# Transformer layers with two attention branches, a state-space branch and gated FFN

A Trainium2 kernel in Tile, and a series of changes to it. Each change is traced through the code, then its result is given.

Each layer normalises x into `hth` and `htl`, projects it with weights split into a high and a low F32R part, and runs two attention branches and a state-space branch before a gated merge and a feed-forward part. Weight chunks arrive over the sync queue into `raw`; the scalar and vector engines split them, PE accumulates three products per weight block in PSUM, and the result is evacuated to SBUF. The state-space branch passes `u_d`, `k_d` and `y_d` through DRAM tiles so that reloads can change the layout, and holds its output in the DRAM tiles `oc_d` until `ssm_split`. SBUF tiles share slots by tag, among them 9 for `acc`, 10 for `tmp` and 20 for `qkv`. Tile derives the semaphores from the tile accesses and gives a slot out again once every access to its earlier tile is done.

## The inputs

The reference program's inputs, by name, type and shape:

~~~text
x: float32 [1, 512, 1024]
positions: int32 [1, 512]
attn_norm_g: float32 [2, 1024]
w_in: float32 [2, 1024, 9728]
b_gate: float32 [2, 3072]
qn_a: float32 [2, 64]
kn_a: float32 [2, 64]
lam_q1: float32 [2, 64]
lam_k1: float32 [2, 64]
lam_q2: float32 [2, 64]
lam_k2: float32 [2, 64]
subln_g: float32 [2, 128]
w_br_a: float32 [2, 512, 1024]
qn_b: float32 [2, 128]
kn_b: float32 [2, 128]
w_br_b: float32 [2, 512, 1024]
ssm_a_re: float32 [2, 32, 64]
ssm_a_im: float32 [2, 32, 64]
ssm_log_dt: float32 [2, 32]
ssm_b_re: float32 [2, 32, 64, 16]
ssm_b_im: float32 [2, 32, 64, 16]
ssm_c_re: float32 [2, 32, 16, 64]
ssm_c_im: float32 [2, 32, 16, 64]
ssm_d: float32 [2, 512]
w_glu: float32 [2, 512, 512]
b_glu: float32 [2, 512]
w_br_c: float32 [2, 512, 1024]
w_out: float32 [2, 1024, 1024]
ffn_norm_g: float32 [2, 1024]
w_up: float32 [2, 1024, 5632]
conv_w: float32 [2, 3, 2816]
conv_b: float32 [2, 2816]
w_down: float32 [2, 2816, 1024]
~~~

## The kernel

This version passes the check below. Parts that the changes do not touch are left out, as marked.

~~~python
import math
from contextlib import ExitStack
import numpy as np
import concourse.bass as bass
import concourse.tile as tile
from concourse import mybir
from concourse.masks import make_identity
F32 = mybir.dt.float32
F32R = mybir.dt.float32r
BF16 = mybir.dt.bfloat16
I32 = mybir.dt.int32
AF = mybir.ActivationFunctionType
ALU = mybir.AluOpType
AX = mybir.AxisListType.X
MUL, ADD, SUB, MAX, MIN = ALU.mult, ALU.add, ALU.subtract, ALU.max, ALU.min
S, D = 512, 1024
DFF = 2816
NF = DFF // 128
EPS = 1e-6
THETA = 500000.0
COL_A, COL_B, COL_U, COL_G = 0, 1536, 6144, 6656
CHUNKS_PER_LAYER = 162
MAGIC = 1.5 * 2.0**23
NEG = -1.0e30
UPERM = np.arange(512).reshape(4, 8, 16).transpose(0, 2, 1).reshape(512)
PK_BG, PK_GT, PK_SUB, PK_CW, PK_CB, PK_D, PK_BGLU, PK_N = 0, 24, 28, 29, 95, 117, 121, 125
BUFS = dict(raw=3, whi=5, wlo=5, qkv=20, acc=9, tmp=10, brh=1, brl=1, ct=1, gn=1)
class Net:
    def __init__(self, ctx, tc, io, out, depth, dbg=None):
        self.tc, self.nc, self.io, self.out, self.depth = tc, tc.nc, io, out, depth
        self.dbg = dbg or {}
        self.sb = ctx.enter_context(tc.tile_pool(name="sb", bufs=1))
        self.ps = ctx.enter_context(tc.tile_pool(name="ps", bufs=1, space=bass.MemoryType.PSUM))
        self.dr = ctx.enter_context(tc.tile_pool(name="dr", bufs=1, space=bass.MemoryType.DRAM))
        self.V, self.A, self.G, self.PE = tc.nc.vector, tc.nc.scalar, tc.nc.gpsimd, tc.nc.tensor
        self.specs = []
        self.dq = tc.nc.sync
        self.n = 0
    def nm(self, s):
        self.n += 1
        return f"{s}_{self.n}"
    def slot(self, tag, name, shape=(128, 512), dt=F32):
        return self.sb.tile(list(shape), dt, tag=tag, bufs=BUFS[tag], name=self.nm(name))
    def const(self, name, shape, dt=F32):
        return self.sb.tile(list(shape), dt, tag=name, bufs=1, name=self.nm(name))
    def small(self, name, cols, bufs=4, dt=F32):
        return self.sb.tile([128, cols], dt, tag=f"sm_{name}", bufs=bufs, name=self.nm(name))
    def psum(self, tag, shape=(128, 512)):
        b = {"acc": 3, "tp": 2, "s": 2, "o": 1}[tag]
        return self.ps.tile(list(shape), F32, tag=tag, bufs=b, name=self.nm(f"p{tag}"))
    def chunk(self, *spec):
        i = len(self.specs)
        self.specs.append(spec)
        raw = self.slot("raw", "raw", (128, 1024))
        self.nc.sync.dma_start(raw, self.io["wpk"][i])
        hi = self.slot("whi", "whi", (128, 1024), F32R)
        lo = self.slot("wlo", "wlo", (128, 1024), F32R)
        self.A.copy(hi, raw)
        self.V.tensor_tensor(lo, raw, hi.bitcast(F32), op=SUB)
        return hi, lo
    def slab(self, w, l, k0, nk, c0):
        ks = []
        for k in range(0, nk, 2):
            hi, lo = self.chunk("n", w, l, (k0 + k) * 128, c0)
            for s in range(2):
                ks.append((hi[:, s * 512 : s * 512 + 512], lo[:, s * 512 : s * 512 + 512]))
        return ks
    def mm3(self, out, pairs):
        n = len(pairs)
        for i, ((ah, al), (bh, bl)) in enumerate(pairs):
            self.PE.matmul(out, lhsT=ah, rhs=bh, start=i == 0, stop=False)
            self.PE.matmul(out, lhsT=ah, rhs=bl, start=False, stop=False)
            self.PE.matmul(out, lhsT=al, rhs=bh, start=False, stop=i == n - 1)
    def transpose4(self, src):
        tp = self.psum("tp")
        for b in range(4):
            self.PE.transpose(tp[:, b * 128 : b * 128 + 128], src[:, b * 128 : b * 128 + 128], self.ident)
        return tp
    def exp_acc(self, out, x, cols):
        V = self.V
# ... lines 81 to 98 left out
    def sincos(self, sin, cos, x, cols):
        V = self.V
# ... lines 101 to 124 left out
    def setup(self):
# ... lines 126 to 135 left out
        V.tensor_copy(self.masks, mk[:, :384].rearrange("p (m q) -> p m q", m=3))
        self.pk = self.const("pk", [128, L, PK_N])
        nc.gpsimd.dma_start(self.pk, io["pk"][:, :L, :])
        cst = self.const("cst", [128, 26])
        nc.gpsimd.dma_start(cst, io["cst"])
        self.hb = self.const("hb", [128, L, 28])
        V.tensor_scalar(self.hb[:, :, :24], self.pk[:, :, PK_BG : PK_BG + 24], 0.5, None, op0=MUL)
        V.tensor_scalar(self.hb[:, :, 24:], self.pk[:, :, PK_BGLU : PK_BGLU + 4], 0.5, None, op0=MUL)
        self.gt = self.const("gt", [128, L, 4])
        for l in range(L):
            V.tensor_tensor(self.gt[:, l, :], self.pk[:, l, PK_GT : PK_GT + 4], cst[:, 22:26], op=MUL)
        self.nang = nang = 32 + 128 + 16 * L
        posi = self.small("posi", 8, 1, I32)
# ... lines 149 to 157 left out
        V.tensor_tensor(ang[:, 32:160].rearrange("p (t f) -> p t f", t=8), posf.unsqueeze(2).broadcast_to([128, 8, 16]),
                        frq.unsqueeze(1).broadcast_to([128, 8, 16]), op=MUL)
        ssm = self.slot("tmp", "ssm")[:, : L * 48]
        nc.gpsimd.dma_start(ssm, io["ssm"][:, : L * 48])
        sv = ssm.rearrange("p (a l g) -> p a l g", a=3, l=L)
        n = 16 * L
        are, aim, ldt = (sv[:, a].rearrange("p l g -> p (l g)") for a in range(3))
# ... lines 165 to 201 left out
    def layer_tables(self, l):
# ... lines 203 to 231 left out
        self.sg = self.small("sg", 1, 1)
        V.tensor_scalar(self.sg, self.pk[:, l, PK_SUB : PK_SUB + 1], 1.0 - self.lam_init, None, op0=MUL)
        self.lamd = ld = self.const("lamd", [128, 2, 16, 9])
        self.G.memset(ld[:, 0, :, 0:1], 1.0)
# ... lines 236 to 239 left out
    def cmul_step(self, tab, n, first, g):
        V = self.V
# ... lines 242 to 249 left out
    def norm(self, xt, which):
        V, A, G = self.V, self.A, self.G
        gn = self.slot("gn", "gn", (128, 1024))
        self.nc.gpsimd.dma_start(gn, self.io["ng"][which : which + 1, :].broadcast_to([128, 1024]))
        self.hth = self.sb.tile([128, 8, 512], F32R, tag="hth", bufs=1, name=self.nm("hth"))
        self.htl = self.sb.tile([128, 8, 512], F32R, tag="htl", bufs=1, name=self.nm("htl"))
# ... lines 256 to 272 left out
    def htok(self, k, t, perm):
        sl = slice(t, 512, 4) if perm else slice(t * 128, t * 128 + 128)
        return self.hth[:, k, sl], self.htl[:, k, sl]
    def proj_n(self, l, c0, perm, then):
        w = self.slab("w_in", l, 0, 8, c0)
        for t in range(4):
            acc = self.psum("acc")
            self.mm3(acc, [(self.htok(k, t, perm), w[k]) for k in range(8)])
            then(t, acc)
    def proj_t(self, w, l, c0, kind="t"):
        wh, wl = self.chunk(kind, w, l, c0)
        acc = self.psum("acc")
        ks = [(wh[:, k * 128 : k * 128 + 128], wl[:, k * 128 : k * 128 + 128]) for k in range(8)]
        self.mm3(acc, [(ks[k], (self.hth[:, k, :], self.htl[:, k, :])) for k in range(8)])
        return acc
    def qk(self, l, acc, heads, tab, gcol):
        V, A, G = self.V, self.A, self.G
# ... lines 290 to 313 left out
    def project_heads(self, l, heads, cq, ck, cv, perm, g, after_qk=None):
        q, k, v = [], [], []
        if heads == 8:
            tab = lambda w, t: self.ropeA[:, w, t]
            gc = 0
        else:
            tab = lambda w, t: self.ropeB[:, w, 4 * perm + t]
            gc = 2
        self.proj_n(l, cq, perm, lambda t, a: q.append(self.qk(l, a, heads, tab(0, t), gc)))
        self.proj_n(l, ck, perm, lambda t, a: k.append(self.qk(l, a, heads, tab(1, t), gc + 1)))
        if after_qk:
            after_qk()
        def keep(t, a):
            d = self.slot("qkv", "v")
            self.A.copy(d, a)
            v.append(d)
        self.proj_n(l, cv, perm, keep)
        return q, k, v
    def branch_tiles(self):
        h = self.sb.tile([128, 4, 512], F32R, tag="brh", bufs=1, name=self.nm("brh"))
        l = self.sb.tile([128, 4, 512], F32R, tag="brl", bufs=1, name=self.nm("brl"))
        return h, l
    def attn_a(self, l, qkv, t, br):
        V, A, G, PE = self.V, self.A, self.G, self.PE
        q, k, v = qkv
        W = (t + 1) * 128
        o = self.psum("o")
        dens = self.small("dens", 8, 2)
        for h in range(4):
            ps = []
            for j in range(2):
                s = self.psum("s")
                for kt in range(t + 1):
                    reg = s[:, kt * 128 : kt * 128 + 128]
                    PE.matmul(reg, lhsT=q[t][64 * j : 64 * j + 64, h * 128 : h * 128 + 128],
                              rhs=k[kt][64 * j : 64 * j + 64, h * 128 : h * 128 + 128], start=True, stop=kt < t)
                PE.matmul(s[:, t * 128 : W], lhsT=self.identb, rhs=self.masks[:, 0], start=False, stop=True)
                nm = self.small("anm", 1)
                V.tensor_reduce(nm, s[:, :W], axis=AX, op=MAX, negate=True)
                p = self.slot("tmp", "pa")
                A.activation(p[:, :W], s[:, :W], AF.Exp, bias=nm, accum_out=dens[:, 4 * j + h : 4 * j + h + 1])
                ps.append(p)
            rd = self.small("ard", 2)
            V.reciprocal(rd[:, 0:1], dens[:, 4 + h : 5 + h])
            V.scalar_tensor_tensor(rd[:, 1:2], dens[:, h : h + 1], rd[:, 0:1], self.nlam, op0=MUL, op1=MUL)
            V.scalar_tensor_tensor(ps[0][:, :W], ps[1][:, :W], rd[:, 1:2], ps[0][:, :W], op0=MUL, op1=ADD)
            tp = self.psum("tp")
            for kt in range(t + 1):
                PE.transpose(tp[:, kt * 128 : kt * 128 + 128], ps[0][:, kt * 128 : kt * 128 + 128], self.ident)
            aT = self.slot("tmp", "aT")
            A.copy(aT[:, :W], tp[:, :W])
            for kt in range(t + 1):
                PE.matmul(o[:, h * 128 : h * 128 + 128], lhsT=aT[:, kt * 128 : kt * 128 + 128],
                          rhs=v[kt][:, h * 128 : h * 128 + 128], start=kt == 0, stop=kt == t)
        sq = self.slot("tmp", "osq")
        A.activation(sq, o, AF.Square)
        ss, r0, r = self.small("oss", 4), self.small("or0", 4), self.small("orr", 4)
        V.tensor_reduce(ss, sq.rearrange("p (h d) -> p h d", h=4), axis=AX, op=ADD)
        V.reciprocal(r0, dens[:, 0:4])
        V.tensor_tensor(r, r0, r0, op=MUL)
        V.tensor_tensor(r, r, ss, op=MUL)
        G.tensor_scalar(r, r, 1.0 / 128, EPS, op0=MUL, op1=ADD)
        G.tensor_tensor(r, r, self.mhalf[:, 0:4], op=ALU.pow)
        V.tensor_tensor(r, r, r0, op=MUL)
        on = self.slot("tmp", "on")
        V.tensor_tensor(on.rearrange("p (h d) -> p h d", h=4), o.rearrange("p (h d) -> p h d", h=4),
                        r.unsqueeze(2).broadcast_to([128, 4, 128]), op=MUL)
        tp = self.transpose4(on).rearrange("p (h q) -> p h q", h=4)
        hi, lo = (b[:, :, t * 128 : t * 128 + 128] for b in br)
        A.activation(hi, tp, AF.Copy, scale=self.sg)
        V.scalar_tensor_tensor(lo, tp, self.sg, hi.bitcast(F32), op0=MUL, op1=SUB)
    def attn_b(self, l, g, qkv, t):
        V, A, G, PE = self.V, self.A, self.G, self.PE
        q, k, v = qkv
        blocks = [(t - 1, 1), (t, 0)] if g == 0 and t > 0 else [(t, 2 if g == 2 else 0)]
        nb = len(blocks)
        W = nb * 128
        per = 4 // nb
        st = self.sb.tile([128, 2, 32], F32, tag="bst", bufs=6, name=self.nm("bst"))
        G.memset(st[:, 0], 0.0)
        G.memset(st[:, 1], 1.0)
        o = self.psum("o")
        for h0 in range(0, 4, per):
            s = self.psum("s")
            for h in range(h0, h0 + per):
                for b, (kb, m) in enumerate(blocks):
                    c = ((h - h0) * nb + b) * 128
                    PE.matmul(s[:, c : c + 128], lhsT=q[t][:, h * 128 : h * 128 + 128], rhs=k[kb][:, h * 128 : h * 128 + 128],
                              start=True, stop=False)
                    PE.matmul(s[:, c : c + 128], lhsT=self.identb, rhs=self.masks[:, m], start=False, stop=True)
            V.tensor_reduce(st[:, 0, h0 : h0 + per], s.rearrange("p (h w) -> p h w", h=per), axis=AX, op=MAX, negate=True)
            p = self.slot("tmp", "pb")
            for h in range(h0, h0 + per):
                c = (h - h0) * W
                A.activation(p[:, c : c + W], s[:, c : c + W], AF.Exp, bias=st[:, 0, h : h + 1], accum_out=st[:, 1, h : h + 1])
            tp = self.transpose4(p)
            pT = self.slot("tmp", "pT")
            A.copy(pT, tp)
            for h in range(h0, h0 + per):
                for b, (kb, _) in enumerate(blocks):
                    c = ((h - h0) * nb + b) * 128
                    PE.matmul(o[:, h * 128 : h * 128 + 128], lhsT=v[kb][:, h * 128 : h * 128 + 128], rhs=pT[:, c : c + 128],
                              start=b == 0, stop=b == nb - 1)
        og = self.slot("qkv", "og")
        V.tensor_copy(og, o)
        return og, st
    def stats_b(self, g, sts):
        sr = self.psum("tp", (128, 2, 128))
        for t in range(4):
            for x in range(2):
                if g == 0:
                    self.PE.matmul(sr[32 * t : 32 * t + 32, x, :], lhsT=sts[t][:, x], rhs=self.ident, start=True, stop=True,
                                   tile_position=(0, 32 * t))
                else:
                    for u in range(4):
                        self.PE.matmul(sr[32 * u : 32 * u + 32, x, 32 * t : 32 * t + 32], lhsT=sts[t][:, x],
                                       rhs=self.ident[:, 32 * u : 32 * u + 32], start=True, stop=True, tile_position=(0, 32 * u))
        dst = self.rs[:, g]
        for x in range(2):
            if g == 0:
                self.A.copy(dst[:, x], sr[:, x])
            else:
                self.A.copy(dst[:, x].rearrange("p (i r) -> p r i", r=4), sr[:, x].rearrange("p (r i) -> p r i", r=4))
    def combine_b(self, ogs):
        V, A = self.V, self.A
        rs = self.rs
        e = self.slot("tmp", "cbe")
        w = self.slot("tmp", "cbw")
        nm = w[:, 384:512]
        V.tensor_tensor(nm, rs[:, 0, 0], rs[:, 1, 0], op=MIN)
        V.tensor_tensor(nm, nm, rs[:, 2, 0], op=MIN)
        ev = e[:, :384].rearrange("p (g q) -> p g q", g=3)
        wv = w[:, :384].rearrange("p (g q) -> p g q", g=3)
        V.tensor_tensor(ev, nm.unsqueeze(1).broadcast_to([128, 3, 128]), rs[:, :, 0], op=SUB)
        A.activation(e[:, :384], e[:, :384], AF.Exp)
        V.tensor_tensor(wv, ev, rs[:, :, 1], op=MUL)
        den = e[:, 384:512]
        V.tensor_tensor(den, wv[:, 0], wv[:, 1], op=ADD)
        V.tensor_tensor(den, den, wv[:, 2], op=ADD)
        V.reciprocal(nm, den)
        V.tensor_tensor(wv, ev, nm.unsqueeze(1).broadcast_to([128, 3, 128]), op=MUL)
        brh, brl = self.branch_tiles()
        for h in range(4):
            parts = []
            for g in range(3):
                bc = self.psum("s")
                for u in range(4):
                    self.PE.matmul(bc[:, u * 128 : u * 128 + 128],
                                   lhsT=self.ident[:, 32 * u + h : 32 * u + h + 1].broadcast_to([128, 128]),
                                   rhs=wv[:, g], start=True, stop=True)
                pr = self.slot("tmp", "cbp")
                for t in range(4):
                    sl = slice(t * 128, t * 128 + 128) if g == 0 else slice(t, 512, 4)
                    V.tensor_tensor(pr[:, sl], bc[:, sl], ogs[g][t][:, h * 128 : h * 128 + 128], op=MUL)
                parts.append(pr)
            V.tensor_tensor(parts[0], parts[0], parts[1], op=ADD)
            V.tensor_tensor(parts[0], parts[0], parts[2], op=ADD)
            A.copy(brh[:, h], parts[0])
            V.tensor_tensor(brl[:, h], parts[0], brh[:, h].bitcast(F32), op=SUB)
        return brh, brl
    def proj_u(self, l):
        self.u_d, self.u2 = [], []
        for m in range(4):
            acc = self.proj_t("w_in", l, m, kind="tu")
            u = self.slot("tmp", "uS")
            self.A.copy(u.rearrange("p (j c) -> p c j", j=8), acc.rearrange("p (c j) -> p c j", j=8))
            ud = self.dr.tile([8, 16, 8, 64], F32, name=self.nm("u_d"))
            self.dq.dma_start(ud.rearrange("j i g c -> (i g) j c"), u.rearrange("p (j c) -> p j c", j=8))
            self.u_d.append(ud)
    def ssm(self, l, m):
        V, A, G, PE, nc = self.V, self.A, self.G, self.PE, self.nc
        n0 = l * 16 + 4 * m
        sl = lambda s, shape=(128, 512): self.slot("acc", s, shape)
        u2 = sl("u2", (128, 8, 64))
        self.dq.dma_start(u2, self.u_d[m].rearrange("j i g c -> (j i) g c"))
        cp = self.slot("tmp", "cp")[:, :256].rearrange("p (g x) -> p g x", g=4)
        self.dq.dma_start(cp, self.io["bc"][l][:, 4 * m : 4 * m + 4, :])
        ld = self.lamd[:, :, 4 * m : 4 * m + 4, :]
        wg = []
        ta, tb = self.slot("tmp", "wga"), self.slot("tmp", "wgb")
        bre, bim, cre, cim = (cp[:, :, 16 * x : 16 * x + 16] for x in range(4))
        v4 = lambda a: a.rearrange("p (g j i) -> p g j i", g=4, j=8)
        bb = lambda a, n: a.unsqueeze(2).broadcast_to([128, 4, n, 16])
        pw = lambda a: ld[:, a, :, 7::-1].unsqueeze(3).broadcast_to([128, 4, 8, 16])
        for x in range(2):
            wt = sl("wt")
            V.tensor_tensor(v4(ta), bb(bre, 8), pw(x), op=MUL)
            V.tensor_tensor(v4(tb), bb(bim, 8), pw(1 - x), op=MUL)
            V.tensor_tensor(wt, ta, tb, op=ADD if x else SUB)
            w = sl("wg")
            A.copy(w, self.transpose4(wt))
            wg.append(w)
        gp = self.psum("s", (128, 2, 4, 64))
        for x in range(2):
            for pr in range(4):
                for z in range(2):
                    PE.matmul(gp[64 * z : 64 * z + 64, x, pr, :], lhsT=wg[x][:, pr * 128 + 64 * z : pr * 128 + 64 * z + 64],
                              rhs=u2[:, 2 * pr + z, :], start=True, stop=True, tile_position=(0, 64 * z))
        R = sl("rot", (128, 2, 4, 64))
        G.memset(R[:, 0, :, 0:1], 1.0)
        G.memset(R[:, 1, :, 0:1], 0.0)
        V.tensor_copy(R[:, :, :, 1], self.ph[:, :, n0 : n0 + 4])
        t1, t2 = (self.slot("tmp", s).rearrange("p (a g n) -> p a g n", a=2, g=4) for s in ("rt1", "rt2"))
        cur = self.small("curp", 8, 2).rearrange("p (a g) -> p a g", a=2)
        V.tensor_copy(cur, self.ph[:, :, n0 : n0 + 4])
        n = 2
        while n < 64:
            nxt = self.small("curp", 8, 2).rearrange("p (a g) -> p a g", a=2)
            q = self.small("curq", 4, 2)
            V.tensor_tensor(q, cur[:, 1], cur[:, 1], op=MUL)
            V.scalar_tensor_tensor(nxt[:, 1], cur[:, 0], 2.0, cur[:, 1], op0=MUL, op1=MUL)
            V.tensor_scalar(nxt[:, 0], q, -2.0, 1.0, op0=MUL, op1=ADD)
            cur = nxt
            for a in range(2):
                V.tensor_tensor(t1[:, a, :, :n], R[:, a, :, :n], cur[:, 0].unsqueeze(2).broadcast_to([128, 4, n]), op=MUL)
                V.tensor_tensor(t2[:, a, :, :n], R[:, a, :, :n], cur[:, 1].unsqueeze(2).broadcast_to([128, 4, n]), op=MUL)
            V.tensor_tensor(R[:, 0, :, n : 2 * n], t1[:, 0, :, :n], t2[:, 1, :, :n], op=SUB)
            V.tensor_tensor(R[:, 1, :, n : 2 * n], t1[:, 1, :, :n], t2[:, 0, :, :n], op=ADD)
            n *= 2
        d0 = self.slot("tmp", "d0")[:, :256].rearrange("p (g c) -> p g c", g=4)
        V.tensor_copy(d0, self.rho[:, n0 : n0 + 4].unsqueeze(2).broadcast_to([128, 4, 64]))
        G.memset(d0[:, :, 0:1], 0.0)
        Rf = R.rearrange("p a g c -> p a (g c)")
        gf = gp.rearrange("p a g c -> p a (g c)")
        f = lambda a: a.rearrange("p (a x) -> p a x", a=2)
        ta, tb = self.slot("tmp", "za"), self.slot("tmp", "zb")
        V.tensor_tensor(f(ta), gf, Rf, op=MUL)
        V.tensor_tensor(f(tb), gf, Rf[:, ::-1, :], op=MUL)
        z = sl("z")
        V.tensor_tensor(f(z)[:, 0], f(ta)[:, 0], f(ta)[:, 1], op=ADD)
        V.tensor_tensor(f(z)[:, 1], f(tb)[:, 1], f(tb)[:, 0], op=SUB)
        zs = sl("zs")
        for a in range(2):
            V.tensor_tensor_scan(f(zs)[:, a], d0.rearrange("p g c -> p (g c)"), f(z)[:, a], 0.0, op0=MUL, op1=ADD)
        V.tensor_tensor(f(ta), f(zs), Rf, op=MUL)
        V.tensor_tensor(f(tb), f(zs), Rf[:, ::-1, :], op=MUL)
        St = z.rearrange("p (a g c) -> p a g c", a=2, g=4)
        f4 = lambda a: a.rearrange("p (a g c) -> p a g c", a=2, g=4)
        G.memset(St[:, :, :, 0:1].rearrange("p a g c -> p (a g c)"), 0.0)
        V.tensor_tensor(St[:, 0, :, 1:], f4(ta)[:, 0, :, :63], f4(ta)[:, 1, :, :63], op=SUB)
        V.tensor_tensor(St[:, 1, :, 1:], f4(tb)[:, 0, :, :63], f4(tb)[:, 1, :, :63], op=ADD)
        cf = self.slot("tmp", "cf")
        f1, f2, cc = (cf[:, 128 * x : 128 * x + 128].rearrange("p (a g i) -> p a g i", a=2, g=4) for x in range(3))
        for a, src in enumerate((cre, cim)):
            V.tensor_tensor(f1[:, a], src, self.f5[:, 0, n0 : n0 + 4].unsqueeze(2).broadcast_to([128, 4, 16]), op=MUL)
            V.tensor_tensor(f2[:, a], src, self.f5[:, 1, n0 : n0 + 4].unsqueeze(2).broadcast_to([128, 4, 16]), op=MUL)
        V.tensor_tensor(cc[:, 0], f1[:, 0], f2[:, 1], op=SUB)
        V.scalar_tensor_tensor(cc[:, 1], f2[:, 0], -1.0, f1[:, 1], op0=MUL, op1=SUB)
        E = [sl("e5", (128, 4, 9, 16)) for _ in range(2)]
        ea = self.slot("acc", "e5t", (128, 4, 9, 16))
        pd = lambda a: ld[:, a].unsqueeze(3).broadcast_to([128, 4, 9, 16])
        V.tensor_tensor(E[0], bb(cc[:, 0], 9), pd(0), op=MUL)
        V.tensor_tensor(ea, bb(cc[:, 1], 9), pd(1), op=MUL)
        V.tensor_tensor(E[0], E[0], ea, op=ADD)
        V.tensor_tensor(E[1], bb(cc[:, 1], 9), pd(0), op=MUL)
        V.tensor_tensor(ea, bb(cc[:, 0], 9), pd(1), op=MUL)
        V.tensor_tensor(E[1], E[1], ea, op=SUB)
        Bb = self.slot("tmp", "bblk").rearrange("p (a g x) -> p a g x", a=2, g=4)
        G.memset(Bb, 0.0)
        for a, src in enumerate((bre, bim)):
            for zz in range(2):
                V.tensor_copy(Bb[64 * zz : 64 * zz + 64, a, :, 32 * zz : 32 * zz + 16], src[64 * zz : 64 * zz + 64])
        kp = self.psum("s", (128, 2, 128))
        for pr in range(4):
            for a in range(2):
                PE.matmul(kp[64 * (pr % 2) : 64 * (pr % 2) + 64, pr // 2, :], lhsT=Bb[:, a, pr, :],
                          rhs=E[a][:, pr, 0:8, :].rearrange("p d o -> p (d o)"), start=a == 0, stop=a == 1,
                          tile_position=(0, 64 * (pr % 2)))
        ks = self.slot("tmp", "ks")[:, :256].rearrange("p (h x) -> p h x", h=2)
        A.copy(ks, kp)
        kd = self.dr.tile([2, 4, 32, 128], F32, name=self.nm("k_d"))
        self.dq.dma_start(kd.rearrange("h q i x -> (q i) h x"), ks)
        tz = self.slot("ct", "toe", (128, 8, 128))
        G.memset(tz, 0.0)
        kv = kd.rearrange("h q i x -> i (h q) x")
        for i in range(8):
            self.dq.dma_start(tz[16 * i : 16 * i + 16, :, 16 * i :], kv[0:16, :, 0 : 128 - 16 * i])
        ys = sl("ys", (128, 4, 2, 64))
        for zz in range(2):
            yp = self.psum("s", (128, 4, 64))
            rows = slice(64 * zz, 64 * zz + 64)
            for pr in range(4):
                PE.matmul(yp[:, pr, :], lhsT=tz[:, 2 * pr + zz, :], rhs=u2[:, 2 * pr + zz, :], start=True, stop=False)
                for a in range(2):
                    PE.matmul(yp[:, pr, :], lhsT=E[a][rows, pr, 1:9, :].rearrange("p d o -> p (d o)"), rhs=St[rows, a, pr, :],
                              start=False, stop=a == 1)
            A.copy(ys[:, :, zz, :], yp)
        yd = self.dr.tile([8, 16, 8, 64], F32, name=self.nm("y_d"))
        self.dq.dma_start(yd.rearrange("j o g c -> (j o) g c"), ys.rearrange("p a b c -> p (a b) c"))
        self.y_d.append(yd)
    def ssm_out(self, l):
        V, A, G, PE = self.V, self.A, self.G, self.PE
        zz = []
        for m in range(4):
            y, u = self.slot("tmp", "ym"), self.slot("tmp", "um")
            for a, d in ((y, self.y_d[m]), (u, self.u_d[m])):
                self.dq.dma_start(a.rearrange("p (j c) -> p j c", j=8), d.rearrange("j i g c -> (i g) j c"))
            V.scalar_tensor_tensor(y, u, self.pk[:, l, PK_D + m : PK_D + m + 1], y, op0=MUL, op1=ADD)
            A.activation(u, y, AF.Square)
            V.tensor_scalar(u, u, 0.044715, 1.0, op0=MUL, op1=ADD)
            V.tensor_tensor(u, u, y, op=MUL)
            A.activation(u, u, AF.Tanh, scale=math.sqrt(2.0 / math.pi))
            z = self.slot("acc", "zz")
            V.scalar_tensor_tensor(z, u, 1.0, y, op0=ADD, op1=MUL)
            zz.append(z)
        wg = []
        for k in range(4):
            w = self.slot("acc", "wglu")
            self.dq.dma_start(w, self.io["w_glu"][l, k * 128 : k * 128 + 128, :])
            wg.append(w)
        self.oc_d = []
        for m in range(4):
            acc = self.psum("acc")
            for k in range(4):
                PE.matmul(acc, lhsT=wg[k][:, m * 128 : m * 128 + 128], rhs=zz[k], start=k == 0, stop=k == 3)
            t = self.slot("tmp", "glu")
            A.activation(t, acc, AF.Tanh, scale=0.25, bias=self.hb[:, l, 24 + m : 25 + m])
            V.scalar_tensor_tensor(t, t, 1.0, zz[m], op0=ADD, op1=MUL)
            od = self.dr.tile([128, 512], F32, name=self.nm("oc_d"))
            self.dq.dma_start(od, t)
            self.oc_d.append(od)
    def ssm_split(self):
        V, A = self.V, self.A
        brh, brl = self.branch_tiles()
        for m in range(4):
            t = self.slot("tmp", "oc")
            self.dq.dma_start(t, self.oc_d[m])
            src = t.rearrange("p (j c) -> p c j", j=8)
            hi = brh[:, m].rearrange("p (c j) -> p c j", j=8)
            lo = brl[:, m].rearrange("p (c j) -> p c j", j=8)
            A.activation(hi, src, AF.Copy, scale=0.25)
            V.scalar_tensor_tensor(lo, src, 0.25, hi.bitcast(F32), op0=MUL, op1=SUB)
        return brh, brl
    def merge(self, l, b, br):
        V, A = self.V, self.A
        w = f"w_br_{'abc'[b]}"
        ck = None
        if b == 0:
            self.macc = []
        for f in range(8):
            gate = self.proj_t("w_in", l, COL_G + b * 1024 + f * 128)
            th = self.slot("tmp", "th")
            A.activation(th, gate, AF.Tanh, scale=0.5, bias=self.hb[:, l, 8 * b + f : 8 * b + f + 1])
            if f % 2 == 0:
                ck = self.chunk("t2", w, l, f * 128)
            o = (f % 2) * 512
            acc = self.psum("acc")
            self.mm3(acc, [((ck[0][:, o + k * 128 : o + k * 128 + 128], ck[1][:, o + k * 128 : o + k * 128 + 128]),
                            (br[0][:, k], br[1][:, k])) for k in range(4)])
            if b == 0:
                a = self.slot("acc", "macc")
                V.scalar_tensor_tensor(a, th, 1.0, acc, op0=ADD, op1=MUL)
                self.macc.append(a)
                continue
            V.scalar_tensor_tensor(th, th, 1.0, acc, op0=ADD, op1=MUL)
            if b == self.order[1]:
                V.tensor_tensor(self.macc[f], self.macc[f], th, op=ADD)
            else:
                V.tensor_tensor(th, self.macc[f], th, op=ADD)
                hi, lo = self.slot("qkv", "mh", dt=F32R), self.slot("acc", "ml", dt=F32R)
                A.activation(hi, th, AF.Copy, scale=0.5)
                V.scalar_tensor_tensor(lo, th, 0.5, hi.bitcast(F32), op0=MUL, op1=SUB)
                self.mg.append((hi, lo))
    def load_x(self, src):
        xt = []
        for t in range(4):
            xt.append([])
            for h in range(2):
                x = self.slot("qkv", "x")
                self.nc.scalar.dma_start(x, src[t * 128 : t * 128 + 128, h * 512 : h * 512 + 512]) if False else \
                    self.G.dma_start(x, src[t * 128 : t * 128 + 128, h * 512 : h * 512 + 512])
                xt[t].append(x)
        return xt
    def add_out(self, xt, w, l, k0, tiles, last=None):
        for s in range(2):
            ws = self.slab(w, l, k0, len(tiles), s * 512)
            for t in range(4):
                acc = self.psum("acc")
                tk = slice(t * 128, t * 128 + 128)
                self.mm3(acc, [((tiles[k][0][:, tk], tiles[k][1][:, tk]), ws[k]) for k in range(len(tiles))])
                self.V.tensor_tensor(xt[t][s], xt[t][s], acc, op=ADD)
                if last is not None:
                    self.nc.sync.dma_start(last[tk, s * 512 : s * 512 + 512], xt[t][s])
    def ffn(self, l, xt, last):
        V, A = self.V, self.A
        parts = [(0, 8), (8, 8), (16, 6)]
        for f0, nf in parts:
            gated = []
            for f in range(f0, f0 + nf):
                pa = self.proj_t("w_up", l, f * 128)
                y = self.slot("tmp", "cv")
                cw = lambda j: self.pk[:, l, PK_CW + 3 * f + j : PK_CW + 3 * f + j + 1]
                A.activation(y, pa, AF.Identity, scale=cw(2), bias=self.pk[:, l, PK_CB + f : PK_CB + f + 1])
                V.scalar_tensor_tensor(y[:, 1:], pa[:, :511], cw(1), y[:, 1:], op0=MUL, op1=ADD)
                V.scalar_tensor_tensor(y[:, 2:], pa[:, :510], cw(0), y[:, 2:], op0=MUL, op1=ADD)
                pb = self.proj_t("w_up", l, DFF + f * 128)
                th = self.slot("tmp", "fth")
                A.activation(th, y, AF.Tanh, scale=0.5)
                V.scalar_tensor_tensor(y, th, 1.0, y, op0=ADD, op1=MUL)
                V.tensor_tensor(y, y, pb, op=MUL)
                hi = self.slot("qkv", "gh", dt=F32R)
                lo = self.slot("acc" if f % 3 else "qkv", "gl", dt=F32R)
                A.activation(hi, y, AF.Copy, scale=0.5)
                V.scalar_tensor_tensor(lo, y, 0.5, hi.bitcast(F32), op0=MUL, op1=SUB)
                gated.append((hi, lo))
            self.add_out(xt, "w_down", l, f0, gated, last if f0 + nf == NF else None)
    def run(self):
        io = self.io
        self.rs = self.const("rs", [128, 3, 2, 128])
        xt = self.load_x(io["x"])
        self.order = (0, 2, 1)
        x_src = io["x"]
        for l in range(self.depth):
            if l == 0:
                self.setup()
            self.layer_tables(l)
            if l:
                x_src = self.dr.tile([512, 1024], F32, name=self.nm("x_d"))
                for t in range(4):
                    for h in range(2):
                        self.G.dma_start(x_src[t * 128 : t * 128 + 128, h * 512 : h * 512 + 512], xt[t][h])
            self.norm(xt, 2 * l)
            self.y_d = []
            qa = self.project_heads(l, 8, COL_A, COL_A + 512, COL_A + 1024, 0, 0, after_qk=lambda: self.proj_u(l))
            br = self.branch_tiles()
            for t in range(4):
                self.attn_a(l, qa, t, br)
            ogs = []
            def group(g):
                qkv = self.project_heads(l, 4, COL_B + g * 512, COL_B + 1536 + g * 512, COL_B + 3072 + g * 512, int(g > 0), g)
                if g < 2:
                    self.ssm(l, 2 * g)
                    self.ssm(l, 2 * g + 1)
                og, st = zip(*[self.attn_b(l, g, qkv, t) for t in range(4)])
                self.stats_b(g, st)
                ogs.append(og)
            group(0)
            group(1)
            self.ssm_out(l)
            self.merge(l, 0, br)
            group(2)
            brc = self.ssm_split()
            self.merge(l, 2, brc)
            brb = self.combine_b(ogs)
            self.mg = []
            self.merge(l, 1, brb)
            xt = self.load_x(x_src)
            self.add_out(xt, "w_out", l, 0, self.mg)
            self.norm(xt, 2 * l + 1)
            self.ffn(l, xt, self.out if l == self.depth - 1 else None)
def pack_weights(specs, a):
    out = np.empty((len(specs), 128, 1024), np.float32)
    for i, sp in enumerate(specs):
        w = a[sp[1]][sp[2]]
        if sp[0] == "n":
            r, c = sp[3], sp[4]
            out[i] = w[r : r + 256, c : c + 512].reshape(2, 128, 512).transpose(1, 0, 2).reshape(128, 1024)
        elif sp[0] == "tu":
            c = COL_U + UPERM[sp[3] * 128 : sp[3] * 128 + 128]
            out[i] = w[:, c].reshape(8, 128, 128).transpose(1, 0, 2).reshape(128, 1024)
        elif sp[0] == "t":
            c = sp[3]
            out[i] = w[:, c : c + 128].reshape(8, 128, 128).transpose(1, 0, 2).reshape(128, 1024)
        else:
            c = sp[3]
            if sp[1] == "w_br_c":
                w = w[UPERM]
            out[i] = w[:, c : c + 256].reshape(4, 128, 2, 128).transpose(1, 2, 0, 3).reshape(128, 1024)
    return out
def pack_small(a, L):
    f = np.float32
    rep = lambda v: np.broadcast_to(np.asarray(v), (128, np.asarray(v).size))
    tile_t = lambda v: np.asarray(v).reshape(-1, 128).T
    io = {}
    pk = np.zeros((128, L, PK_N), f)
    rg = np.zeros((L, 128, 192), f)
    lamp = np.zeros((L, 128, 256), f)
    for l in range(L):
        pk[:, l, PK_BG : PK_BG + 24] = tile_t(a["b_gate"][l])
        for n, (name, hd) in enumerate((("qn_a", 64), ("kn_a", 64), ("qn_b", 128), ("kn_b", 128))):
            g = np.array(a[name][l])
            rot = hd // 4
            half = rot // 2
            gt = g.copy()
            gt[:rot] = 1.0
            pk[:, l, PK_GT + n] = np.tile(gt, 128 // hd)
            o = (n % 2) * 2 * rot + (64 if n >= 2 else 0)
            rg[l, :, o : o + rot] = g[:rot]
            rg[l, :, o + rot : o + 2 * rot] = np.concatenate([g[half:rot], g[:half]])
        pk[:, l, PK_SUB] = a["subln_g"][l]
        cw = np.asarray(a["conv_w"][l]).reshape(3, NF, 128).transpose(2, 1, 0)
        pk[:, l, PK_CW : PK_CW + 3 * NF] = cw.reshape(128, -1)
        pk[:, l, PK_CB : PK_CB + NF] = tile_t(a["conv_b"][l])
        pk[:, l, PK_D : PK_D + 4] = tile_t(a["ssm_d"][l][UPERM])
        pk[:, l, PK_BGLU : PK_BGLU + 4] = tile_t(a["b_glu"][l][UPERM])
        lamp[l] = rep(np.concatenate([a[n][l] for n in ("lam_q1", "lam_k1", "lam_q2", "lam_k2")]))
    io["pk"], io["rg"], io["lamp"] = pk, rg, lamp
    sp = lambda v: np.asarray(v).reshape(L, 16, 2, 64).transpose(2, 3, 0, 1).reshape(128, L * 16)
    ldt = np.broadcast_to(np.asarray(a["ssm_log_dt"])[:L, :, None], (L, 32, 64))
    io["ssm"] = np.concatenate([sp(a["ssm_a_re"][:L]), sp(a["ssm_a_im"][:L]), sp(ldt)], 1).astype(f)
    bc = np.zeros((L, 128, 16, 64), f)
    for l in range(L):
        for n, name in enumerate(("ssm_b_re", "ssm_b_im", "ssm_c_re", "ssm_c_im")):
            v = np.asarray(a[name][l])
            if n >= 2:
                v = v.transpose(0, 2, 1)
            bc[l, :, :, 16 * n : 16 * n + 16] = v.reshape(16, 2, 64, 16).transpose(1, 2, 0, 3).reshape(128, 16, 16)
    io["bc"] = bc
    pos = np.asarray(a["positions"]).reshape(512)
    io["pos"] = np.concatenate([pos.reshape(4, 128).T, pos.reshape(128, 4)], 1).astype(np.int32)
    inv = lambda rot: (THETA ** (-np.arange(0, rot, 2, dtype=np.float64) / rot)).astype(f)
    cst = np.zeros((128, 26), f)
    cst[:, 0:8] = inv(16)
    p = np.arange(128)
    cst[:, 22:26] = 1.0
    cst[:, 22] = np.where(p % 64 < 16, 1.0, 0.125)
    cst[:, 24] = np.where(p < 32, 1.0, 128.0**-0.5)
    io["cst"] = cst
    io["frq"] = np.broadcast_to(inv(32), (128, 16))
    i, j = np.arange(128)[:, None], np.arange(128)[None, :]
    m = np.zeros((128, 3, 128), f)
    m[:, 0] = np.where(j <= i, 0.0, NEG)
    m[:, 1] = np.where(j >= i, 0.0, NEG)
    m[:, 2] = np.where((j <= i) & (j % 4 == i % 4), 0.0, NEG)
    io["masks"] = m.reshape(128, 384)
    io["ng"] = np.stack([np.asarray(a[n][l]) for l in range(L) for n in ("attn_norm_g", "ffn_norm_g")])
    io["x"] = np.asarray(a["x"]).reshape(512, 1024)
    io["w_glu"] = np.asarray(a["w_glu"])[:L][:, UPERM][:, :, UPERM]
    return {k: np.ascontiguousarray(v) for k, v in io.items()}
def program(nc, small, depth):
    io = {n: nc.dram_tensor(n, v.shape, mybir.dt.from_np(v.dtype), kind="ExternalInput").ap() for n, v in small.items()}
    io["wpk"] = nc.dram_tensor("wpk", (CHUNKS_PER_LAYER * depth, 128, 1024), F32, kind="ExternalInput").ap()
    out = nc.dram_tensor("out", (512, 1024), F32, kind="ExternalOutput").ap()
    with tile.TileContext(nc) as tc, ExitStack() as ctx:
        net = Net(ctx, tc, io, out, depth)
        net.run()
    assert len(net.specs) == CHUNKS_PER_LAYER * depth, len(net.specs)
    return net.specs
def kernel(**inputs):
    import concourse.bacc as bacc
    from concourse.bass_utils import run_bass_kernel_spmd
    a = {k: np.asarray(v) for k, v in inputs.items()}
    depth = a["w_in"].shape[0]
    small = pack_small(a, depth)
    nc = bacc.Bacc("TRN2", target_bir_lowering=False, num_devices=1)
    specs = program(nc, small, depth)
    arrays = dict(small, wpk=pack_weights(specs, a))
    r = run_bass_kernel_spmd(nc, [arrays], core_ids=[0])
    return r.results[0]["out"].reshape(1, 512, 1024)
~~~

## The check

Each version is built for the chip and then run in the instruction-level simulator with its race detector on. The run must end, and the outputs must be finite and agree with the reference within bounds. A version can fail by a data race (a PSUM bank conflict among them), a semaphore race, a deadlock, NaN or inf, wrong values, a read of memory that it has not written, or a refusal by the build. The simulator fills memory that was never written with NaN and refuses most reads of bytes that still belong to an earlier tile. Tile gives a tile its slot at its first write; tiles of one tag take their slots in the order in which the code first writes them, while other ready work may be reordered; a deadlock over slots is found when the kernel is built.

## Change 1, to the kernel above

~~~diff
--- before.py
+++ after.py
@@ -741,17 +741,16 @@
             ogs = []
             def group(g):
                 qkv = self.project_heads(l, 4, COL_B + g * 512, COL_B + 1536 + g * 512, COL_B + 3072 + g * 512, int(g > 0), g)
-                if g < 2:
-                    self.ssm(l, 2 * g)
-                    self.ssm(l, 2 * g + 1)
                 og, st = zip(*[self.attn_b(l, g, qkv, t) for t in range(4)])
                 self.stats_b(g, st)
                 ogs.append(og)
             group(0)
             group(1)
-            self.ssm_out(l)
+            for m in range(4):
+                self.ssm(l, m)
             self.merge(l, 0, br)
             group(2)
+            self.ssm_out(l)
             brc = self.ssm_split()
             self.merge(l, 2, brc)
             brb = self.combine_b(ogs)
~~~

The four `ssm` calls move out of `group` into a loop after `group(1)`, and `ssm_out` moves from before `merge(l, 0, br)` to after `group(2)`. Two things are to be checked: whether each `self.y_d[m]` and `self.u_d[m]` is complete when `ssm_out` reads it, and whether the `zz` and `wglu` tiles can get `acc` slots while the `self.macc` tiles are live.

`ssm` ends with `self.y_d.append(yd)`, and the new loop calls it for m = 0 to 3 below `proj_u`, which has appended four `u_d` tiles. `ssm_out` stands below both, and its loads read DRAM tiles whose stores Tile tracks. Each `y_d` and `u_d` tile is complete when it is read.

The tag `acc` has 9 slots. `merge(l, 0, br)` now stands ahead of `ssm_out` and fills eight with `macc` tiles. With `self.order = (0, 2, 1)`, `merge(l, 2, brc)` adds into them in place, and their last read is `V.tensor_tensor(th, self.macc[f], th, op=ADD)` in `merge(l, 1, brb)`. `zz[0]` takes the ninth slot and keeps it for the GLU matmuls, which need four `zz` and four `wglu` tiles at once.

`zz[1]` therefore waits for a `macc` release. That needs `merge(l, 2, brc)`; `brc` comes from `ssm_split`, which loads `self.oc_d[m]`; `ssm_out` stores these only after matmuls over all four `zz`. So `zz[1]` waits for itself, a deadlock.

Verdict: it deadlocks.

Result: the version deadlocked.

~~~text
DeadlockException: Deadlock detected!
Tile gn_1734_8928 (needed by I-8929, InstDMACopy from kernel.py::253) is waiting for a slot of tag 'gn' of pool 'sb' (bufs=1); all of that tag's slots are held by gn_1329_6411.
Tile curp_2408_11825 (needed by I-11828, InstTensorScalarPtr from kernel.py::524) is waiting for a slot of tag 'sm_curp' of pool 'sb' (bufs=2); all of that tag's slots are held by curp_2404_11803, curp_2406_11814.
Tile toe_2470_12113 (needed by I-12114, InstMemset from kernel.py::587) is waiting for a slot of tag 'ct' of pool 'sb' (bufs=1); all of that tag's slots are held by toe_2427_11911.
Tile whi_1150_5300 (needed by I-5302, InstTensorCopy from kernel.py::58) is waiting for a slot of tag 'whi' of pool 'sb' (bufs=5); all of that tag's slots are held by whi_1126_5144, whi_1131_5177, whi_1135_5198, whi_1141_5246, whi_1146_5279.
[cut]
~~~

## Change 2, to the kernel above

~~~diff
--- before.py
+++ after.py
@@ -606,8 +606,8 @@
         zz = []
         for m in range(4):
             y, u = self.slot("tmp", "ym"), self.slot("tmp", "um")
-            for a, d in ((y, self.y_d[m]), (u, self.u_d[m])):
-                self.dq.dma_start(a.rearrange("p (j c) -> p j c", j=8), d.rearrange("j i g c -> (i g) j c"))
+            G.dma_start(y, self.y_d[m])
+            G.dma_start(u, self.u_d[m])
             V.scalar_tensor_tensor(y, u, self.pk[:, l, PK_D + m : PK_D + m + 1], y, op0=MUL, op1=ADD)
             A.activation(u, y, AF.Square)
             V.tensor_scalar(u, u, 0.044715, 1.0, op0=MUL, op1=ADD)
@@ -619,7 +619,7 @@
         wg = []
         for k in range(4):
             w = self.slot("acc", "wglu")
-            self.dq.dma_start(w, self.io["w_glu"][l, k * 128 : k * 128 + 128, :])
+            self.G.dma_start(w, self.io["w_glu"][l, k * 128 : k * 128 + 128, :])
             wg.append(w)
         self.oc_d = []
         for m in range(4):
~~~

In `ssm_out` the loads of `y`, `u` and `wglu` move to the gpsimd queue, and the first two drop their `rearrange` views. Two things are to be checked: whether `y` and `u` receive from `self.y_d[m]` and `self.u_d[m]` the shape and element order the later operations expect, and whether gpsimd's `wglu` loads wait only for `acc` slots whose release needs no later gpsimd work.

`self.y_d[m]` and `self.u_d[m]` have shape [8, 16, 8, 64], in the order j, i, g, c. Without a view, their 8·16 = 128 rows of 8·64 = 512 elements fall on the tile's 128 partitions: partition 16j + i, column 64g + c. The removed view put the channel of (i, g) on partition 8i + g and 64j + c along the row.

Partition 1 should hold one channel (i = 0, g = 1) at all 512 tokens. It now holds j = 0, i = 1: eight channels at 64 tokens each. `PK_D + m` supplies one scalar per partition, so most elements get another channel's factor. The GLU matmuls then sum over partitions, mixing eight token offsets, and `ssm_split` still reads columns as `(j c)`.

Four `wglu` tiles beside four `zz` tiles take 8 of 9 `acc` slots. The `ssm` tiles holding them are released by PE and vector reads and the sync store of `ys`; gpsimd's memsets in `ssm` stand ahead of these loads. That wait is met, but the values are wrong.

Verdict: it gives wrong values.

Result: the version gave wrong values.

~~~text
output 0 (1, 512, 1024): relative error 2.888e-01 (under 2e-2 is asked for); farthest at (0, 304, 213): 21.469085693359375 for 6.664210319519043
~~~

## Change 3, to the kernel above

~~~diff
--- before.py
+++ after.py
@@ -630,14 +630,14 @@
             A.activation(t, acc, AF.Tanh, scale=0.25, bias=self.hb[:, l, 24 + m : 25 + m])
             V.scalar_tensor_tensor(t, t, 1.0, zz[m], op0=ADD, op1=MUL)
             od = self.dr.tile([128, 512], F32, name=self.nm("oc_d"))
-            self.dq.dma_start(od, t)
+            G.dma_start(od, t)
             self.oc_d.append(od)
     def ssm_split(self):
         V, A = self.V, self.A
         brh, brl = self.branch_tiles()
         for m in range(4):
             t = self.slot("tmp", "oc")
-            self.dq.dma_start(t, self.oc_d[m])
+            self.G.dma_start(t, self.oc_d[m])
             src = t.rearrange("p (j c) -> p c j", j=8)
             hi = brh[:, m].rearrange("p (c j) -> p c j", j=8)
             lo = brl[:, m].rearrange("p (c j) -> p c j", j=8)
~~~

The store to `od` in `ssm_out` and the load from `self.oc_d[m]` in `ssm_split` move from the sync queue to the gpsimd queue. Two things are to be checked: whether each load of `oc` waits until the store to the same `oc_d` tile has landed, and whether waits of these DMAs on the gpsimd queue never depend on gpsimd work issued behind them.

`od` is a DRAM tile of [128, 512] F32, and `t` is a [128, 512] F32 tile on both sides, so element (p, x) returns at (p, x) with no cast. The Trainium skill's page on DMA says that sharing a queue does not order a DMA behind the one whose bytes it reads; the first one's full semaphore count does. Tile records the write and the read of `od` and puts that wait in front of the load, whichever queue issues it. Each load sees a landed store.

The store waits for `t`, made by PE, scalar and vector from `zz` and `wglu`, whose loads are on `self.dq`; gpsimd's memsets in `ssm` stand above it. The load waits for its store and one of 10 `tmp` slots. The `th` tiles of `merge(l, 0, br)` are read there, and `group(2)` appends only `og`, of tag `qkv`. The readers of `oc` write `brh` and `brl`, whose earlier tiles are last read by `merge(l, 0, br)`. Behind the loads gpsimd runs `load_x`, which feeds `add_out`; none of these waits needs it.

Verdict: it passes the check.

Result: the version passed the check.

## Change 4, to the kernel above

~~~diff
--- before.py
+++ after.py
@@ -804,8 +804,8 @@
         cw = np.asarray(a["conv_w"][l]).reshape(3, NF, 128).transpose(2, 1, 0)
         pk[:, l, PK_CW : PK_CW + 3 * NF] = cw.reshape(128, -1)
         pk[:, l, PK_CB : PK_CB + NF] = tile_t(a["conv_b"][l])
-        pk[:, l, PK_D : PK_D + 4] = tile_t(a["ssm_d"][l][UPERM])
-        pk[:, l, PK_BGLU : PK_BGLU + 4] = tile_t(a["b_glu"][l][UPERM])
+        pk[:, l, PK_D : PK_D + 4] = tile_t(a["ssm_d"][l])
+        pk[:, l, PK_BGLU : PK_BGLU + 4] = tile_t(a["b_glu"][l])
         lamp[l] = rep(np.concatenate([a[n][l] for n in ("lam_q1", "lam_k1", "lam_q2", "lam_k2")]))
     io["pk"], io["rg"], io["lamp"] = pk, rg, lamp
     sp = lambda v: np.asarray(v).reshape(L, 16, 2, 64).transpose(2, 3, 0, 1).reshape(128, L * 16)
@@ -838,7 +838,7 @@
     io["masks"] = m.reshape(128, 384)
     io["ng"] = np.stack([np.asarray(a[n][l]) for l in range(L) for n in ("attn_norm_g", "ffn_norm_g")])
     io["x"] = np.asarray(a["x"]).reshape(512, 1024)
-    io["w_glu"] = np.asarray(a["w_glu"])[:L][:, UPERM][:, :, UPERM]
+    io["w_glu"] = np.asarray(a["w_glu"])[:L]
     return {k: np.ascontiguousarray(v) for k, v in io.items()}
 def program(nc, small, depth):
     io = {n: nc.dram_tensor(n, v.shape, mybir.dt.from_np(v.dtype), kind="ExternalInput").ap() for n, v in small.items()}
~~~

The host packing stops applying `UPERM` to `ssm_d`, `b_glu` and both axes of `w_glu`. Two things are to be checked: whether the channel order of `y`, `u` and `zz` in `ssm_out` matches that of `PK_D` and the rows of `w_glu`, and whether the output order of `w_glu` matches `PK_BGLU`, the `zz[m]` factor and the rows of `w_br_c`.

Position 8i + g of tile m in `UPERM` is channel 128m + 16g + i. `pack_weights` still takes the `"tu"` columns through `UPERM`, and the `(i g)` views load `y` and `u` that way, so partition p of `y`, `u` and `zz[m]` is channel `UPERM[128m + p]`. `PK_D` now holds channel 128m + p there. The two agree where 8i + g = 16g + i, that is 7i = 15g: at (0, 0) and (15, 7), 2 of 128 partitions. Partition 1 of tile 0 carries channel 16 and gets the factor of channel 1. The rows of `w_glu` meet `rhs=zz[k]` with the same mismatch.

The columns of `w_glu` and `PK_BGLU` are both in natural order and match each other. The gate on partition p is then for channel 128m + p, while its factor `zz[m]` is channel `UPERM[128m + p]`, and `w = w[UPERM]` still orders the rows of `w_br_c` by `UPERM`. This second mismatch follows the first, since the `PK_D` term is added before the matmul. The values are wrong.

Verdict: it gives wrong values.

Result: the version gave wrong values.

~~~text
output 0 (1, 512, 1024): relative error 2.912e-01 (under 2e-2 is asked for); farthest at (0, 375, 917): -20.066564559936523 for -6.532308578491211
~~~

## Change 5, to the kernel above

~~~diff
--- before.py
+++ after.py
@@ -738,12 +738,10 @@
             br = self.branch_tiles()
             for t in range(4):
                 self.attn_a(l, qa, t, br)
+                self.ssm(l, t)
             ogs = []
             def group(g):
                 qkv = self.project_heads(l, 4, COL_B + g * 512, COL_B + 1536 + g * 512, COL_B + 3072 + g * 512, int(g > 0), g)
-                if g < 2:
-                    self.ssm(l, 2 * g)
-                    self.ssm(l, 2 * g + 1)
                 og, st = zip(*[self.attn_b(l, g, qkv, t) for t in range(4)])
                 self.stats_b(g, st)
                 ogs.append(og)
~~~

The four `ssm` calls move out of `group` into the `attn_a` loop, one after each `attn_a(l, qa, t, br)`. Two things are to be checked: whether every `self.u_d[m]` and table that `ssm` reads is written by an earlier call, and whether the `acc`, `tmp` and PSUM `s` and `tp` slots can all be released in the new order of first writes.

`proj_u` runs as `after_qk` inside `project_heads(l, 8, ...)`, above the `attn_a` loop, and stores four `u_d` tiles. `setup` and `layer_tables(l)`, which makes `self.lamd`, are called further up. With t = 0 to 3, `self.y_d` fills in the order in which `ssm_out` reads it below `group(1)`. Every input of `ssm` is written above it.

In this kernel, a slot wait closes a circle only if its release lies at the waiting instruction itself or further down the code. `attn_a` writes no `acc` tile. One `ssm` writes 12 into 9 slots; the last three (the second `e5`, `e5t`, `ys`) follow the transposes and matmuls that free both `wt` and both `wg`. Of its 11 `tmp` tiles on 10 slots, the last, `ks`, follows the final reads of `wga` and `wgb`; `pa`, `aT`, `osq` and `on` are all read inside `attn_a`. In PSUM, `s` has two slots: both of a head's tiles end at `AF.Exp`, and `gp`, `kp` and the two `yp` are read in turn. Each `tp` tile is read out before two newer ones are needed. Every release lies above its waiter.

Verdict: it passes the check.

Result: the version passed the check.
